# A change to a kernel

A Trainium2 kernel in Tile. Each change is traced through the code before it is run; then its result is given, and at the end why.

## The inputs

From the reference program:

~~~python
D_MODEL = 2048
BATCH = 1
SEQ = 256
DEPTH = 1
MEM_LEN = 256
CONV_WIDTH = 1024
CONV_K = 31
SSM_WIDTH = 1024
SSM_GROUP = 16
SSM_GROUPS = SSM_WIDTH // SSM_GROUP
SSM_STATE = 64
XA_HEADS = 4
XA_HEAD_DIM = D_MODEL // XA_HEADS
D_FF = 5632
FFN_K = 3
EPS = 1e-6
DT_MIN = 1e-3
DT_MAX = 1e-1
IN_COLS = 2 * CONV_WIDTH + SSM_WIDTH + 2 * D_MODEL
kernel_name = "griffin_gated_conformer_s5_hybrid"
_drawn_inputs = setup_inputs
def setup_inputs(seed: int = 0) -> dict:
    key = jax.random.key(seed)
    ks = iter(jax.random.split(key, 40))
    def nrm(shape, scale):
        return jax.random.normal(next(ks), shape, jnp.float32) * scale
    def gain(shape):
        return 1.0 + nrm(shape, 0.02)
    L = DEPTH
    n = jnp.arange(SSM_STATE, dtype=jnp.float32)
    a_re = -0.5 + nrm((L, SSM_GROUPS, SSM_STATE), 0.01)
    a_im = math.pi * n[None, None, :] + nrm((L, SSM_GROUPS, SSM_STATE), 0.01)
    log_dt = jax.random.uniform(next(ks), (L, SSM_GROUPS), jnp.float32,
                                math.log(DT_MIN), math.log(DT_MAX))
    return {
        "x": nrm((BATCH, SEQ, D_MODEL), 1.0),
        "mem": nrm((BATCH, MEM_LEN, D_MODEL), 1.0),
        "mix_norm_g": gain((L, D_MODEL)),
        "w_in": nrm((L, D_MODEL, IN_COLS), D_MODEL ** -0.5),
        "conv_dw_w": nrm((L, CONV_K, CONV_WIDTH), CONV_K ** -0.5),
        "conv_dw_b": nrm((L, CONV_WIDTH), 0.02),
        "conv_ln_g": gain((L, CONV_WIDTH)),
        "conv_ln_b": nrm((L, CONV_WIDTH), 0.02),
        "conv_w_pw": nrm((L, CONV_WIDTH, D_MODEL), CONV_WIDTH ** -0.5),
        "ssm_a_re": a_re,
        "ssm_a_im": a_im,
        "ssm_log_dt": log_dt,
        "ssm_b_re": nrm((L, SSM_GROUPS, SSM_STATE, SSM_GROUP), (2 * SSM_GROUP) ** -0.5),
        "ssm_b_im": nrm((L, SSM_GROUPS, SSM_STATE, SSM_GROUP), (2 * SSM_GROUP) ** -0.5),
        "ssm_c_re": nrm((L, SSM_GROUPS, SSM_GROUP, SSM_STATE), SSM_STATE ** -0.5),
        "ssm_c_im": nrm((L, SSM_GROUPS, SSM_GROUP, SSM_STATE), SSM_STATE ** -0.5),
        "ssm_d": nrm((L, SSM_WIDTH), 1.0),
        "ssm_w_glu": nrm((L, SSM_WIDTH, 2 * D_MODEL), SSM_WIDTH ** -0.5),
        "w_out": nrm((L, D_MODEL, D_MODEL), D_MODEL ** -0.5),
        "xa_norm_g": gain((L, D_MODEL)),
        "mem_norm_g": gain((L, D_MODEL)),
        "xa_w_q": nrm((L, D_MODEL, D_MODEL), D_MODEL ** -0.5),
        "xa_w_kv": nrm((L, D_MODEL, 2 * D_MODEL), D_MODEL ** -0.5),
        "xa_w_o": nrm((L, D_MODEL, D_MODEL), D_MODEL ** -0.5),
        "ffn_norm_g": gain((L, D_MODEL)),
        "ffn_w_up": nrm((L, D_MODEL, 2 * D_FF), D_MODEL ** -0.5),
        "ffn_dw_w": nrm((L, FFN_K, 2 * D_FF), FFN_K ** -0.5),
        "ffn_w_down": nrm((L, D_FF, D_MODEL), D_FF ** -0.5),
        "final_norm_g": gain((D_MODEL,)),
    }
def setup_inputs(seed=0):
    import zlib
    import numpy as np
    out = dict(_drawn_inputs(seed))
    spreads = {}
    factors = {'mix_norm_g': 5.92,
     'conv_dw_b': 4.057,
     'conv_ln_g': 6.924,
     'conv_ln_b': 8.0,
     'ssm_a_re': 8.0,
     'ssm_a_im': 3.495,
     'ssm_log_dt': 3.572,
     'ssm_b_re': 4.967,
     'ssm_b_im': 4.943,
     'ssm_c_re': 4.972,
     'ssm_c_im': 4.917,
     'xa_norm_g': 8.0,
     'mem_norm_g': 8.0,
     'ffn_norm_g': 3.976,
     'final_norm_g': 2.733}
    for name, (base, spread) in spreads.items():
        noise = np.random.default_rng([zlib.crc32(name.encode()), seed]).standard_normal(out[name].shape)
        drawn = base * np.exp(spread * noise) if base else spread * noise
        out[name] = __import__('jax').numpy.asarray(drawn.astype(out[name].dtype))
    for name, factor in factors.items():
        out[name] = (out[name] * factor).astype(out[name].dtype)
    return out
~~~

## The kernel

This version passes the check below.

~~~python
import math
from contextlib import ExitStack
import concourse.bass as bass
import concourse.tile as tile
from concourse import mybir
from concourse._compat import with_exitstack
F32 = mybir.dt.float32
F32R = mybir.dt.float32r
AF = mybir.ActivationFunctionType
ALU = mybir.AluOpType
AX = mybir.AxisListType
PSUM = bass.MemoryType.PSUM
DRAM = bass.MemoryType.DRAM
D = 2048
T = 256
EPS = 1e-6
MAGIC = 12582912.0
TWO_PI = 6.2831850
C1 = 6.28125
C2 = 0.0019353071795864769
PAIRS = (range(0, 6), range(6, 11))
XSCALE = 1.0 / math.sqrt(512.0)
PC = {}
_o = 0
for _n, _w in (("mix_g", 16), ("xa_g", 16), ("mem_g", 16), ("ffn_g", 16), ("fin_g", 16),
               ("cdw", 248), ("cdb", 8), ("lng", 8), ("lnb", 8), ("sd", 8),
               ("a_re", 32), ("a_im", 32), ("ldt", 32), ("fdw", 264)):
    PC[_n] = (_o, _o + _w)
    _o += _w
PCOLS = _o
CCOLS = 128 + 128 + 64
class Body:
    AHEAD = 2
    RAW = 3
    ROOM = 1.5
    def __init__(self, ctx, tc, i, out):
        self.ctx, self.tc, self.i, self.out = ctx, tc, i, out
        nc = self.nc = tc.nc
        self.const = ctx.enter_context(tc.tile_pool(name="const", bufs=1))
        self.wp = ctx.enter_context(tc.tile_pool(name="wp", bufs=1))
        self.xa = ctx.enter_context(tc.tile_pool(name="xa", bufs=1))
        self.sp = ctx.enter_context(tc.tile_pool(name="sp", bufs=1))
        self.mmp = ctx.enter_context(tc.tile_pool(name="mmp", bufs=2, space=PSUM))
        self.axp = ctx.enter_context(tc.tile_pool(name="axp", bufs=4, space=PSUM))
        self.dp = ctx.enter_context(tc.tile_pool(name="dp", bufs=1, space=DRAM))
        self.bg, self.later = [], []
        self.slot = self.loaded = self.prepped = 0
        self.raws, self.split = {}, {}
        self.spare = 0.0
        self.n = 0
        self.plan = self.order()
    def order(self):
        o = []
        def g(w, blocks, kqs):
            o.extend((w, nb, kq) for nb in blocks for kq in kqs)
        k4, k2 = range(4), range(2)
        g("w_in", (4, 5, 2, 0, 3, 1, *range(6, 14)), k4)
        g("xa_w_kv", range(8), k4)
        g("conv_w_pw", range(4), k2)
        for b in range(4):
            g("ssm_w_glu", (4 + b, b), k2)
        g("w_out", range(4), k4)
        g("xa_w_q", range(4), k4)
        g("xa_w_o", (0, 1), range(3))
        g("xa_w_o", (0, 1), (3,))
        g("xa_w_o", (2, 3), k4)
        for pairs in PAIRS:
            for q in pairs:
                g("ffn_w_up", (q, 11 + q), k4)
            g("ffn_w_down", range(4), pairs)
        return o
    def nm(self, s):
        self.n += 1
        return f"{s}_{self.n}"
    def st(self, shape=(128, 4, 256), dt=F32, tag="st", bufs=3):
        return self.sp.tile(list(shape), dt, tag=tag, name=self.nm(tag), bufs=bufs)
    def xc(self):
        return self.st(tag="xc", bufs=2)
    def aux(self):
        return self.axp.tile([128, 512], F32, tag="aux", name=self.nm("aux"))
    def par(self, name, j=0, n=1):
        a = PC[name][0] + j
        return self.prm[:, a:a + n]
    def setup(self):
        nc = self.nc
        self.cst = self.const.tile([128, CCOLS], F32, name="cst")
        self.prm = self.const.tile([128, PCOLS], F32, name="prm")
        self.col = self.const.tile([128, 4], F32, name="col")
        self.ident = self.cst[:, 0:128]
        self.ones = self.cst[:, 128:256]
        self.tv = self.cst[:, 256:320]
        nc.vector.memset(self.col[:, 0:1], EPS)
        nc.vector.memset(self.col[:, 1:2], math.pi / 2)
        self.epsc = self.col[:, 0:1]
        self.hpic = self.col[:, 1:2]
        nc.scalar.activation(self.col[:, 2:3], self.col[:, 0:1], AF.Tanh)
    def defer(self, k, fn, us=0.0):
        self.later.append((self.slot + k, us, fn))
    def spread(self, gen, cost, until):
        self.bg.append([gen, cost, until, 0.0, 0])
        return gen
    def step(self, b):
        try:
            c = next(b[0])
            if c < 0:
                b[4] = self.slot - c
                return 0.0
            b[1] -= c
            b[3] -= c
            return c
        except StopIteration:
            self.bg.remove(b)
            return 0.0
    def pump(self):
        self.spare = min(self.spare, 0.0) + self.ROOM
        for x in [x for x in self.later if x[0] <= self.slot]:
            self.later.remove(x)
            self.spare -= x[1]
            x[2]()
        for b in list(self.bg):
            b[3] += max(b[1], 0.5) / max(1, b[2] - self.slot)
        for b in list(self.bg):
            while b in self.bg and b[3] > 0 and b[4] <= self.slot and self.spare > 0:
                self.spare -= self.step(b)
        self.slot += 1
    def drain(self, g):
        for b in list(self.bg):
            if b[0] is g:
                while b in self.bg:
                    self.step(b)
    def load(self, n):
        while self.loaded < min(n, len(self.plan)):
            w, nb, kq = self.plan[self.loaded]
            raw = self.wp.tile([128, 4, 512], F32, tag="raw", name=self.nm("raw"), bufs=self.RAW)
            if self.loaded == 0:
                for h in range(2):
                    self.nc.sync.dma_start(out=raw[:, 2 * h:2 * h + 2, :], in_=self.i[w][nb, kq][:, 2 * h:2 * h + 2, :])
            else:
                self.nc.sync.dma_start(out=raw, in_=self.i[w][nb, kq])
            self.raws[self.loaded] = raw
            self.loaded += 1
    def prep(self, upto):
        nc = self.nc
        while self.prepped <= upto and self.prepped < 2 * len(self.plan):
            s = self.prepped
            i, h = divmod(s, 2)
            if h == 0:
                self.load(i + self.RAW)
            hi, lo = (self.wp.tile([128, 2, 512], F32R, tag=t, name=self.nm(t), bufs=self.AHEAD + 1) for t in ("hi", "lo"))
            src = self.raws[i][:, 2 * h:2 * h + 2, :]
            nc.scalar.copy(hi, src)
            nc.vector.tensor_sub(lo, src, hi.bitcast(F32))
            self.split[s] = hi, lo
            if h == 1:
                del self.raws[i]
            self.prepped += 1
    def piece(self, w, nb, kq):
        for h in range(2):
            assert self.plan[self.slot // 2] == (w, nb, kq) and self.slot % 2 == h
            self.prep(self.slot + self.AHEAD)
            hi, lo = self.split.pop(self.slot)
            for k in range(2):
                yield 2 * h + k, hi[:, k, :], lo[:, k, :]
            self.pump()
    def mm_piece(self, ps, w, nb, kq, xh, xl, first, last):
        nc = self.nc
        for kt, wh, wl in self.piece(w, nb, kq):
            for ct in range(4):
                o = ps[:, ct // 2, (ct % 2) * 256:(ct % 2) * 256 + 256]
                c = slice(ct * 128, ct * 128 + 128)
                st = first and kt == 0 and ct % 2 == 0
                nc.tensor.matmul(o, wh[:, c], xh[:, kt, :], start=st, stop=False, skip_group_check=True)
                nc.tensor.matmul(o, wh[:, c], xl[:, kt, :], start=False, stop=False, skip_group_check=True)
            for ct in range(4):
                o = ps[:, ct // 2, (ct % 2) * 256:(ct % 2) * 256 + 256]
                c = slice(ct * 128, ct * 128 + 128)
                nc.tensor.matmul(o, wl[:, c], xh[:, kt, :], start=False, stop=last and kt == 3, skip_group_check=True)
    def mm_tile(self):
        return self.mmp.tile([128, 2, 512], F32, tag="mm", name=self.nm("mm"))
    def gemm(self, w, nb, xs, kqs=None, after=None):
        ps = self.mm_tile()
        kqs = list(range(len(xs))) if kqs is None else kqs
        for n, kq in enumerate(kqs):
            self.mm_piece(ps, w, nb, kq, xs[n][0], xs[n][1], n == 0, n == len(kqs) - 1)
            if after is not None:
                after(n)
        return ps.rearrange("p a (b t) -> p (a b) t", b=2)
    def gemm_tok(self, w, nb, xs):
        nc = self.nc
        ps = self.mm_tile()
        for n, (xh, xl) in enumerate(xs):
            for kt, wh, wl in self.piece(w, nb, n):
                for mt in range(2):
                    m = slice(mt * 128, mt * 128 + 128)
                    st = n == 0 and kt == 0
                    nc.tensor.matmul(ps[:, mt, :], xh[:, kt, m], wh, start=st, stop=False)
                    nc.tensor.matmul(ps[:, mt, :], xl[:, kt, m], wh, start=False, stop=False)
                for mt in range(2):
                    m = slice(mt * 128, mt * 128 + 128)
                    nc.tensor.matmul(ps[:, mt, :], xh[:, kt, m], wl, start=False, stop=n == len(xs) - 1 and kt == 3)
        return ps
    def split_tiles(self, pool, tag, c, bufs=1):
        return tuple(pool.tile([128, 4, 256], F32R, tag=f"{tag}{x}{c}", name=self.nm(tag + x), bufs=bufs)
                     for x in "hl")
    def norm_split(self, src, gname, c, hi, lo):
        nc = self.nc
        for j in range(4):
            nc.scalar.activation(hi[:, j, :], src[:, j, :], AF.Copy, scale=self.par(gname, 4 * c + j))
        for j in range(4):
            nc.vector.scalar_tensor_tensor(out=lo[:, j, :], in0=src[:, j, :], scalar=self.par(gname, 4 * c + j),
                                           in1=hi[:, j, :].bitcast(F32), op0=ALU.mult, op1=ALU.subtract)
        self.spare -= 1.6
    def plain_split(self, src, hi, lo):
        self.nc.scalar.copy(hi, src)
        self.nc.vector.tensor_sub(lo, src, hi.bitcast(F32))
        self.spare -= 1.1
    def sq_acc(self, src, acc, first):
        nc = self.nc
        if first:
            nc.scalar.activation(acc, src, AF.Square)
        else:
            sq = self.st()
            nc.scalar.activation(sq, src, AF.Square)
            self.defer(1, lambda: nc.vector.tensor_add(acc, acc, sq), 1.1)
    def acc_tile(self):
        return self.sp.tile([128, 4, 256], F32, tag="acc", name=self.nm("acc"), bufs=1)
    def rs_tile(self):
        return self.sp.tile([128, 256], F32, tag="rs", name=self.nm("rs"), bufs=3)
    def fold(self, acc):
        nc = self.nc
        nc.vector.tensor_add(acc[:, 0:2, :], acc[:, 0:2, :], acc[:, 2:4, :])
        nc.vector.tensor_add(acc[:, 0, :], acc[:, 0, :], acc[:, 1, :])
        return acc[:, 0, :]
    def colsum(self, s):
        ps = self.aux()
        self.nc.tensor.matmul(ps[:, 0:256], self.ones, s, start=True, stop=True)
        return ps[:, 0:256]
    def root(self, ps, n, rs):
        nc = self.nc
        sd = self.rs_tile()
        nc.scalar.activation(sd, ps, AF.Sqrt, scale=1.0 / n, bias=self.epsc)
        nc.vector.reciprocal(rs, sd)
    def rs_later(self, acc, n, at):
        rs = self.rs_tile()
        box = []
        self.defer(at[0], lambda: self.fold(acc), 1.0)
        self.defer(at[1], lambda: box.append(self.colsum(acc[:, 0, :])))
        self.defer(at[2], lambda: self.root(box[0], n, rs), 1.7)
        return rs
    def bc4(self, rs):
        return rs.unsqueeze(1).to_broadcast([128, 4, 256])
    def scaled(self, out, ps, rs):
        self.nc.vector.tensor_tensor(out=out, in0=ps, in1=self.bc4(rs), op=ALU.mult)
        self.spare -= 1.2
    def store(self, dst, src, k=1):
        self.defer(k, lambda: self.nc.sync.dma_start(out=dst, in_=src))
    def ssm_prep(self, P):
        nc, par = self.nc, self.par
        v = nc.vector
        W = P.tile([128, 32, 32], F32, tag="co", name="ssw", bufs=1)
        k = [0]
        def new():
            k[0] += 1
            return W[:, k[0] - 1, :]
        def new4():
            k[0] += 4
            return W[:, k[0] - 4:k[0], :]
        ar, dt, va, th, f, t0, t1 = (new() for _ in range(7))
        ai = par("a_im", 0, 32)
        nc.scalar.activation(dt, par("ldt", 0, 32), AF.Exp)
        v.tensor_scalar(ar, par("a_re", 0, 32), -1e-4, None, ALU.min)
        yield -1
        v.tensor_mul(va, dt, ar)
        v.tensor_mul(th, dt, ai)
        v.tensor_scalar(t0, th, 1.0 / (2 * math.pi), MAGIC, ALU.mult, ALU.add)
        v.tensor_scalar(t0, t0, MAGIC, None, ALU.subtract)
        v.scalar_tensor_tensor(out=t1, in0=t0, scalar=-C1, in1=th, op0=ALU.mult, op1=ALU.add)
        v.scalar_tensor_tensor(out=t1, in0=t0, scalar=-C2, in1=t1, op0=ALU.mult, op1=ALU.add)
        v.tensor_scalar(f, t1, 1.0 / (2 * math.pi), None, ALU.mult)
        yield 0.8
        fk = P.tile([128, 4, 32], F32, name="fk")
        mg = P.tile([128, 4, 32], F32, name="mg")
        vk, rk = new4(), new4()
        for q in range(4):
            v.tensor_scalar(fk[:, q, :], f, float(q + 1), None, ALU.mult)
            v.tensor_scalar(vk[:, q, :], va, float(q + 1), None, ALU.mult)
        v.tensor_scalar(rk, fk, MAGIC, MAGIC, ALU.add, ALU.subtract)
        v.tensor_sub(fk, fk, rk)
        yield 1.0
        yield -1
        th2, sh = new(), new()
        sn, cs = new4(), new4()
        nc.scalar.activation(mg, vk, AF.Exp)
        nc.scalar.activation(th2, va, AF.Tanh, scale=0.5)
        nc.scalar.activation(sh, fk[:, 0, :], AF.Sin, scale=TWO_PI / 2)
        nc.scalar.activation(sn, fk, AF.Sin, scale=TWO_PI)
        nc.scalar.activation(cs, fk, AF.Abs)
        nc.scalar.activation(cs, cs, AF.Sin, scale=-TWO_PI, bias=self.hpic)
        yield -2
        v.tensor_mul(sn, sn, mg)
        v.tensor_mul(cs, cs, mg)
        self.r4, self.f4 = mg[:, 3, :], fk[:, 3, :]
        nr, den, zr, zi = (new() for _ in range(4))
        v.tensor_scalar(t0, th2, -1.0, 1.0, ALU.mult, ALU.add)
        v.reciprocal(t0, t0)
        v.tensor_mul(t0, t0, th2)
        v.tensor_mul(t1, sh, sh)
        v.tensor_mul(t1, t1, mg[:, 0, :])
        v.tensor_sub(nr, t0, t1)
        v.tensor_scalar(nr, nr, 2.0, None, ALU.mult)
        yield 1.3
        ni = sn[:, 0, :]
        v.tensor_mul(den, ar, ar)
        v.tensor_mul(t0, ai, ai)
        v.tensor_add(den, den, t0)
        v.reciprocal(den, den)
        v.tensor_mul(t0, nr, ar)
        v.tensor_mul(t1, ni, ai)
        v.tensor_add(t0, t0, t1)
        v.tensor_mul(zr, t0, den)
        v.tensor_mul(t0, ni, ar)
        v.tensor_mul(t1, nr, ai)
        v.tensor_sub(t0, t0, t1)
        v.tensor_mul(zi, t0, den)
        yield 1.5
        self.apr, self.api, self.apn = (P.tile([128, 32, 3], F32, name=x) for x in ("apr", "api", "apn"))
        self.zpr, self.zpi = (P.tile([128, 32, 5], F32, name=x) for x in ("zpr", "zpi"))
        for q in range(3):
            v.tensor_copy(self.apr[:, :, 2 - q], cs[:, q, :])
            v.tensor_copy(self.api[:, :, 2 - q], sn[:, q, :])
        v.tensor_scalar(self.apn, self.api, -1.0, None, ALU.mult)
        v.tensor_copy(self.zpr[:, :, 0], zr)
        v.tensor_copy(self.zpi[:, :, 0], zi)
        yield 1.0
        for q in range(4):
            a, b = cs[:, q, :], sn[:, q, :]
            v.tensor_mul(t0, zr, a)
            v.tensor_mul(t1, zi, b)
            v.tensor_sub(self.zpr[:, :, q + 1], t0, t1)
            v.tensor_mul(t0, zr, b)
            v.tensor_mul(t1, zi, a)
            v.tensor_add(self.zpi[:, :, q + 1], t0, t1)
            yield 0.7
    def ssm_tiles(self, P):
        nc = self.nc
        self.bp = P.tile([128, 2, 4, 4, 32], F32, name="bp")
        self.ca = [P.tile([128, 2, 4, 5, 32], F32, name=f"ca{x}") for x in range(2)]
        self.tp = [P.tile([128, 4, 4, 32], F32, name=f"tp{x}") for x in range(2)]
        self.xx = P.tile([128, 2, 4, 64], F32, name="xx")
        self.rr = P.tile([128, 4, 64], F32, name="rr")
        for t in [self.bp, self.xx, self.rr] + self.ca + self.tp:
            nc.gpsimd.memset(t, 0.0)
    def ssm(self, P):
        nc = self.nc
        v = nc.vector
        B4 = [128, 4, 64]
        raws, bt = {}, {}
        def load(b):
            raws[b] = P.tile([128, 4, 4, 16], F32, tag="bcraw", name=self.nm("bcraw"), bufs=2)
            nc.sync.dma_start(out=raws[b], in_=self.i["bc"][b])
        def prod(b, pw, x, n):
            m = P.tile([128, 4, 5, 16], F32, tag="cm", name=self.nm("cm"), bufs=2)
            o = m[:, :, 0:n, :]
            v.tensor_tensor(out=o, in0=pw[:, 4 * b:4 * b + 4, :].unsqueeze(3).to_broadcast([128, 4, n, 16]),
                            in1=x.unsqueeze(2).to_broadcast([128, 4, n, 16]), op=ALU.mult)
            return o
        def put(dst, x, y, f):
            for g in range(2):
                h = slice(64 * g, 64 * g + 64)
                f(dst[h, :, :, 16 * g:16 * g + 16], x[h], y[h])
        def setup_b(b):
            br, bi = raws[b][:, 0], raws[b][:, 1]
            for g in range(2):
                h = slice(64 * g, 64 * g + 64)
                nc.scalar.copy(self.bp[h, 0, :, 3, 16 * g:16 * g + 16], br[h])
                nc.scalar.mul(self.bp[h, 1, :, 3, 16 * g:16 * g + 16], bi[h], -1.0)
            put(self.bp[:, 0, :, 0:3], prod(b, self.apr, br, 3), prod(b, self.api, bi, 3), v.tensor_sub)
            yield 1.1
            put(self.bp[:, 1, :, 0:3], prod(b, self.apn, br, 3), prod(b, self.apr, bi, 3), v.tensor_sub)
            yield 1.1
        def setup_c(b):
            cr, ci = raws[b][:, 2], raws[b][:, 3]
            ca = self.ca[b % 2]
            x, y = prod(b, self.zpr, cr, 5), prod(b, self.zpi, ci, 5)
            yield 0.8
            put(ca[:, 0], x, y, v.tensor_sub)
            yield 0.8
            x, y = prod(b, self.zpr, ci, 5), prod(b, self.zpi, cr, 5)
            yield 0.8
            put(ca[:, 1], x, y, v.tensor_add)
            yield 0.8
        def turn_b(b):
            ps = [self.aux() for _ in range(2)]
            for ri in range(2):
                for p in range(4):
                    nc.tensor.transpose(ps[ri][:, p * 128:p * 128 + 128], self.bp[:, ri, p].rearrange("p i c -> p (i c)"), self.ident)
            yield -1
            bt[b] = P.tile([128, 2, 4, 128], F32, tag="bt", name=self.nm("bt"), bufs=1)
            for ri in range(2):
                nc.scalar.copy(bt[b][:, ri], ps[ri].rearrange("p (q s) -> p q s", q=4))
        def direct(b):
            ca, tp = self.ca[b % 2], self.tp[b % 2]
            ps = self.aux()
            for p in range(4):
                for ri in range(2):
                    nc.tensor.matmul(ps[:, p * 32:p * 32 + 32], self.bp[:, ri, p].rearrange("p i c -> p (i c)"),
                                     ca[:, ri, p, 0, :], start=ri == 0, stop=ri == 1)
            yield -1
            gs = P.tile([128, 4, 32], F32, tag="gs", name=self.nm("gs"), bufs=2)
            nc.scalar.copy(gs, ps[:, 0:128].rearrange("p (q c) -> p q c", q=4))
            yield -1
            for j in range(4):
                nc.sync.dma_start(out=tp[0:32 * (j + 1), :, j, :], in_=gs[32 * (3 - j):128, :, :])
        load(0)
        load(1)
        yield -3
        yield from setup_b(0)
        yield from setup_c(0)
        yield -1
        yield from turn_b(0)
        yield from direct(0)
        for b in range(8):
            p4 = slice(4 * b, 4 * b + 4)
            nxt = b + 1 < 8
            ph, rd = (P.tile(B4, F32, tag=t, name=self.nm(t), bufs=1) for t in ("ph", "rd"))
            sn, cs = (P.tile(B4, F32, tag=t, name=self.nm(t), bufs=1) for t in ("tsn", "tcs"))
            v.tensor_tensor(out=ph, in0=self.tv.unsqueeze(1).to_broadcast(B4),
                            in1=self.f4[:, p4].unsqueeze(2).to_broadcast(B4), op=ALU.mult)
            v.tensor_scalar(rd, ph, MAGIC, MAGIC, ALU.add, ALU.subtract)
            v.tensor_sub(ph, ph, rd)
            yield 0.9
            if nxt:
                yield from setup_b(b + 1)
            nc.scalar.activation(sn, ph, AF.Sin, scale=TWO_PI)
            nc.scalar.activation(rd, ph, AF.Abs)
            nc.scalar.activation(cs, rd, AF.Sin, scale=-TWO_PI, bias=self.hpic)
            nc.scalar.copy(self.rr[:, :, 1:64], self.r4[:, p4].unsqueeze(2).to_broadcast([128, 4, 63]))
            bu = self.aux()
            for ri in range(2):
                for p in range(4):
                    o = ri * 256 + p * 64
                    nc.tensor.matmul(bu[:, o:o + 64], bt[b][:, ri, p, :], self.up[:, 4 * b + p, :], start=True, stop=True)
            yield -2
            bu2 = bu.rearrange("p (r t) -> p r t", r=2)
            csb = cs.rearrange("p q t -> p (q t)").unsqueeze(1).to_broadcast([128, 2, 256])
            snb = sn.rearrange("p q t -> p (q t)").unsqueeze(1).to_broadcast([128, 2, 256])
            t1, t2, bb, ww = (P.tile([128, 2, 256], F32, tag=t, name=self.nm(t), bufs=1) for t in ("t1", "t2", "bb", "ww"))
            v.tensor_mul(t1, bu2, csb)
            v.tensor_mul(t2, bu2, snb)
            yield 1.3
            v.tensor_sub(bb[:, 0], t1[:, 0], t2[:, 1])
            v.tensor_add(bb[:, 1], t1[:, 1], t2[:, 0])
            yield 0.7
            rf = self.rr.rearrange("p q t -> p (q t)")
            for ri in range(2):
                v.tensor_tensor_scan(ww[:, ri], rf, bb[:, ri], 0.0, ALU.mult, ALU.add)
            yield 1.2
            if nxt:
                yield from turn_b(b + 1)
            v.tensor_mul(t1, ww, csb)
            v.tensor_mul(t2, ww, snb)
            yield 1.2
            q4 = lambda x: x.rearrange("p (q t) -> p q t", q=4)[:, :, 0:63]
            v.tensor_add(self.xx[:, 0, :, 1:64], q4(t1[:, 0]), q4(t2[:, 1]))
            v.tensor_sub(self.xx[:, 1, :, 1:64], q4(t1[:, 1]), q4(t2[:, 0]))
            yield 0.7
            if nxt:
                yield from setup_c(b + 1)
            else:
                yield -1
            ca, tp = self.ca[b % 2], self.tp[b % 2]
            yps = self.aux()
            for p in range(4):
                o = yps[:, p * 64:p * 64 + 64]
                nc.tensor.matmul(o, tp[:, p].rearrange("p j c -> p (j c)"), self.up[:, 4 * b + p, :], start=True, stop=False)
                for ri in range(2):
                    nc.tensor.matmul(o, ca[:, ri, p, 1:5, :].rearrange("p j c -> p (j c)"), self.xx[:, ri, p, :], start=False, stop=ri == 1)
            yield -1
            ys = P.tile(B4, F32, tag="ys", name=self.nm("ys"), bufs=2)
            nc.scalar.copy(ys, yps[:, 0:256].rearrange("p (q t) -> p q t", q=4))
            yield -1
            for j in range(4):
                nc.sync.dma_start(out=self.yd[b, :, j, :].rearrange("(q c) t -> c q t", q=4), in_=ys[32 * j:32 * j + 32])
            if nxt:
                yield from direct(b + 1)
                if b + 2 < 8:
                    load(b + 2)
    def gelu(self, P):
        nc = self.nc
        gh = P.tile([128, 8, 256], F32R, tag="h", name="gh", bufs=1)
        gl = P.tile([128, 8, 256], F32R, tag="co", name="gl", bufs=1)
        self.gs = [(gh[:, 4 * c:4 * c + 4, :], gl[:, 4 * c:4 * c + 4, :]) for c in range(2)]
        for c in range(2):
            u, y = self.xc(), self.xc()
            nc.sync.dma_start(out=u, in_=self.ud[512 * c:512 * c + 512].rearrange("(k p) i t -> p k (i t)", p=128))
            nc.sync.dma_start(out=y, in_=self.yd[4 * c:4 * c + 4].rearrange("k p i t -> p k (i t)"))
            yield -2
            for k in range(4):
                nc.vector.scalar_tensor_tensor(out=y[:, k, :], in0=u[:, k, :], scalar=self.par("sd", 4 * c + k), in1=y[:, k, :],
                                               op0=ALU.mult, op1=ALU.add)
            yield 1.6
            for k in range(4):
                nc.scalar.activation(u[:, k, :].rearrange("p (t i) -> p i t", i=4),
                                     y[:, k, :].rearrange("p (i t) -> p i t", i=4), AF.Gelu_apprx_tanh)
            nc.scalar.copy(self.gs[c][0], u)
            yield -1
            nc.vector.tensor_sub(self.gs[c][1], u, self.gs[c][0].bitcast(F32))
            yield 1.2
    def conv(self, P):
        nc = self.nc
        v = nc.vector
        co = P.tile([128, 8, 256], F32, tag="co", name="co", bufs=1)
        for k in range(8):
            for j in range(31):
                w = self.cw[:, k * 31 + j:k * 31 + j + 1]
                if j == 0:
                    v.tensor_scalar(co[:, k, :], self.h[:, k, 0:256], w, self.par("cdb", k), ALU.mult, ALU.add)
                else:
                    v.scalar_tensor_tensor(out=co[:, k, :], in0=self.h[:, k, j:j + 256], scalar=w, in1=co[:, k, :],
                                           op0=ALU.mult, op1=ALU.add)
                yield 0.4
        t = self.st()
        v.tensor_add(t, co[:, 0:4, :], co[:, 4:8, :])
        yield 1.1
        s = self.fold(t)
        yield 1.0
        yield -1
        ps = self.colsum(s)
        yield -1
        mb = self.rs_tile()
        nc.scalar.mul(mb, ps, 1.0 / 1024)
        yield -1
        sq = []
        for c in range(2):
            x = co[:, 4 * c:4 * c + 4, :]
            v.tensor_sub(x, x, self.bc4(mb))
            yield 1.1
            yield -1
            sq.append(self.st())
            nc.scalar.activation(sq[c], x, AF.Square)
        yield -1
        v.tensor_add(sq[0], sq[0], sq[1])
        yield 1.1
        s = self.fold(sq[0])
        yield 1.0
        yield -1
        ps = self.colsum(s)
        yield -1
        rs = self.rs_tile()
        self.root(ps, 1024, rs)
        yield 1.7
        ch = P.tile([128, 8, 256], F32R, tag="ch", name="ch", bufs=1)
        cl = P.tile([128, 8, 256], F32R, tag="cl", name="cl", bufs=1)
        self.cs = [(ch[:, 4 * c:4 * c + 4, :], cl[:, 4 * c:4 * c + 4, :]) for c in range(2)]
        for c in range(2):
            x = co[:, 4 * c:4 * c + 4, :]
            v.tensor_mul(x, x, self.bc4(rs))
            yield 1.1
            t = self.st()
            for k in range(4):
                nc.scalar.activation(t[:, k, :], x[:, k, :], AF.Silu, scale=self.par("lng", 4 * c + k),
                                     bias=self.par("lnb", 4 * c + k))
            nc.scalar.copy(self.cs[c][0], t)
            yield -1
            v.tensor_sub(self.cs[c][1], t, self.cs[c][0].bitcast(F32))
            yield 1.1
    def mix(self):
        nc, i = self.nc, self.i
        v = nc.vector
        with self.tc.tile_pool(name="p1", bufs=1) as P:
            ng = PC["cdw"][0]
            nc.sync.dma_start(out=self.prm[:, 0:ng], in_=i["prm"][:, 0:ng])
            xs, xr = [], []
            acc = self.acc_tile()
            def load_x(c):
                x = self.xc() if c < 2 else self.st()
                nc.sync.dma_start(out=x, in_=i["x"][:, 4 * c:4 * c + 4, :])
                xr.append(x)
            def split_x(c):
                xs.append(self.split_tiles(self.xa, "a", c))
                self.norm_split(xr[c], "mix_g", c, *xs[c])
            load_x(0)
            self.load(1)
            load_x(1)
            self.load(2)
            load_x(2)
            nc.sync.dma_start(out=self.cst, in_=i["cst"])
            load_x(3)
            split_x(0)
            self.prep(1)
            nc.sync.dma_start(out=self.prm[:, ng:], in_=i["prm"][:, ng:])
            self.sq_acc(xr[0], acc, True)
            split_x(1)
            self.ssm_tiles(P)
            h = self.h = P.tile([128, 8, 286], F32, tag="h", name="h", bufs=1)
            nc.gpsimd.memset(h[:, :, 0:30], 0.0)
            def first(n):
                if n == 0:
                    self.sq_acc(xr[1], acc, False)
                    split_x(2)
                if n == 1:
                    self.sq_acc(xr[2], acc, False)
                    split_x(3)
                    self.sq_acc(xr[3], acc, False)
                    self.rs_at = self.rs_later(acc, D, (2, 3, 3))
            self.cw = P.tile([128, 248], F32, name="cw")
            self.up = P.tile([128, 32, 64], F32, name="up")
            ud = self.ud = self.dp.tile([1024, 4, 64], F32, name="ud")
            self.yd = self.dp.tile([8, 128, 4, 64], F32, name="yd")
            rs1 = P.tile([128, 256], F32, name="rs1")
            def put_u(b, ub):
                db = ud[512 * b:512 * b + 512]
                self.store(db.rearrange("(k p) i t -> p k (i t)", p=128), ub)
                for q in range(4):
                    self.store(self.up[32 * q:32 * q + 32, 16 * b:16 * b + 16, :], db[:, q, :].rearrange("(q c) t -> c q t", c=32), 4)
            for b in range(2):
                ps = self.gemm("w_in", 4 + b, xs, range(4), after=first if b == 0 else None)
                if b == 0:
                    v.tensor_copy(rs1, self.rs_at)
                    v.tensor_scalar(self.cw, self.par("cdw", 0, 248), 0.5, None, ALU.mult)
                    prep = self.spread(self.ssm_prep(P), 9.0, 18)
                ub = self.st()
                for k in range(4):
                    v.tensor_tensor(out=ub[:, k, :].rearrange("p (i t) -> p t i", i=4),
                                    in0=ps[:, k, :].rearrange("p (t i) -> p t i", i=4),
                                    in1=rs1.rearrange("p (t i) -> p t i", i=4), op=ALU.mult)
                self.spare -= 1.6
                put_u(b, ub)
            ssm = None
            for b in range(2):
                ps = self.gemm("w_in", 2 + b, xs)
                if b == 0:
                    self.drain(prep)
                    ssm = self.spread(self.ssm(P), 96.0, 176)
                th = self.st()
                self.scaled(th, ps, rs1)
                nc.scalar.activation(th, th, AF.Tanh, scale=0.5)
                ps = self.gemm("w_in", b, xs)
                a = self.st()
                self.scaled(a, ps, rs1)
                v.scalar_tensor_tensor(out=h[:, 4 * b:4 * b + 4, 30:286], in0=th, scalar=1.0, in1=a, op0=ALU.add, op1=ALU.mult)
                self.spare -= 1.1
            conv = self.spread(self.conv(P), 114.0, 166)
            gd = self.dp.tile([8, 128, 1024], F32, name="gd")
            ms, mr = [], []
            def load_m(c):
                mr.append(self.xc())
                nc.sync.dma_start(out=mr[c], in_=i["mem"][:, 4 * c:4 * c + 4, :])
            def split_m(c):
                ms.append(self.split_tiles(self.xa, "a", c))
                self.norm_split(mr[c], "mem_g", c, *ms[c])
                self.sq_acc(mr[c], macc, c == 0)
                if c + 2 < 4:
                    self.defer(1, lambda: load_m(c + 2))
            macc = self.acc_tile()
            for b in range(8):
                if b == 7:
                    load_m(0)
                    load_m(1)
                ps = self.gemm("w_in", 6 + b, xs, after=(lambda n: split_m(n - 1) if n else None) if b == 7 else None)
                g = self.st()
                self.scaled(g, ps, rs1)
                nc.scalar.activation(g, g, AF.Tanh, scale=0.5)
                self.store(gd[b], g.rearrange("p k t -> p (k t)"))
            self.kd = self.dp.tile([4, 128, 1024], F32, name="kd")
            self.vd = self.dp.tile([4, 128, 1024], F32, name="vd")
            rsc = P.tile([128, 4], F32, name="rsc")
            box = []
            def mem_cols():
                pc = self.aux()
                for mt in range(2):
                    nc.tensor.matmul(pc[:, 2 * mt:2 * mt + 2], macc[:, 0, mt * 128:mt * 128 + 128], self.ones[:, 0:2], start=True, stop=True)
                box.append(pc)
            def mem_root():
                nc.scalar.activation(rsc, box[0][:, 0:4], AF.Sqrt, scale=1.0 / D, bias=self.epsc)
                v.reciprocal(rsc, rsc)
            def mem_last(n):
                if n == 0:
                    split_m(3)
                    box2.append(self.rs_later(macc, D, (2, 3, 4)))
                    self.defer(3, mem_cols)
                    self.defer(4, mem_root)
            box2 = []
            for b in range(4):
                ps = self.gemm("xa_w_kv", b, ms, range(4), after=mem_last if b == 0 else None)
                t = self.st()
                self.scaled(t, ps, box2[0])
                self.store(self.kd[b], t.rearrange("p k t -> p (k t)"))
            for b in range(4):
                ps = self.gemm_tok("xa_w_kv", 4 + b, ms)
                t = self.st([128, 2, 512])
                for mt in range(2):
                    nc.scalar.activation(t[:, mt, :], ps[:, mt, :], AF.Copy, scale=rsc[:, 2 * mt:2 * mt + 1])
                self.store(self.vd[b], t.rearrange("p k t -> p (k t)"))
            self.drain(conv)
            gelu = self.spread(self.gelu(P), 6.0, 190)
            def load_g(b):
                g = P.tile([128, 4, 256], F32, tag="gt", name=self.nm("gt"), bufs=1)
                nc.sync.dma_start(out=g, in_=gd[b].rearrange("p (k t) -> p k t", k=4))
                return g
            ts = []
            g = load_g(0)
            for b in range(4):
                ps = self.gemm("conv_w_pw", b, self.cs)
                t = self.xa.tile([128, 4, 256], F32, tag=f"al{b}", name=self.nm("t1"), bufs=1)
                v.scalar_tensor_tensor(out=t, in0=g, scalar=1.0, in1=ps, op0=ALU.add, op1=ALU.mult)
                self.spare -= 1.2
                ts.append(t)
                g = load_g(b + 1)
            self.drain(ssm)
            self.drain(gelu)
            self.m = []
            for b in range(4):
                ps = self.gemm("ssm_w_glu", 4 + b, self.gs)
                tg = self.st()
                nc.scalar.activation(tg, ps, AF.Tanh, scale=0.5)
                ps = self.gemm("ssm_w_glu", b, self.gs)
                v.scalar_tensor_tensor(out=tg, in0=tg, scalar=1.0, in1=ps, op0=ALU.add, op1=ALU.mult)
                v.scalar_tensor_tensor(out=tg, in0=g, scalar=1.0, in1=tg, op0=ALU.add, op1=ALU.mult)
                v.scalar_tensor_tensor(out=tg, in0=ts[b], scalar=2.0, in1=tg, op0=ALU.mult, op1=ALU.add)
                self.spare -= 3.5
                if b < 3:
                    g = load_g(5 + b)
                hl = self.split_tiles(self.xa, "a", b)
                self.plain_split(tg, *hl)
                self.m.append(hl)
    def resid(self, b, gname, acc, hl):
        x = self.res[:, 4 * b:4 * b + 4, :]
        if hl is not None:
            self.norm_split(x, gname, b, *hl)
        self.sq_acc(x, acc, b == 0)
    def attend(self, A, xs, rs):
        nc = self.nc
        v = nc.vector
        kv, qs, sm, os_, pts, pvs = {}, {}, {}, {}, {}, {}
        def t4(tag, dt=F32R, shape=(128, 4, 256), bufs=2):
            return A.tile(list(shape), dt, tag=tag, name=self.nm(tag), bufs=bufs)
        def load(h):
            k = self.xc()
            nc.sync.dma_start(out=k, in_=self.kd[h].rearrange("p (k t) -> p k t", k=4))
            kv[h] = t4("kh"), t4("kl")
            self.defer(2, lambda: self.plain_split(k, *kv[h]))
        def loadv(h):
            x = self.xc()
            nc.sync.dma_start(out=x, in_=self.vd[h].rearrange("p (k t) -> p k t", k=4))
            hl = t4("vh", bufs=1), t4("vl", bufs=1)
            self.defer(2, lambda: self.plain_split(x, *hl))
            kv[h] += tuple(y.rearrange("p a t -> p (a t)").rearrange("p (m n) -> p m n", m=2) for y in hl)
        def query(h, after=None):
            ps = self.gemm("xa_w_q", h, xs, after=after)
            q = self.st()
            self.scaled(q, ps, rs)
            qs[h] = t4("qh"), t4("ql")
            self.plain_split(q, *qs[h])
        def score(h):
            kh, kl = kv[h][:2]
            qh, ql = qs[h]
            ps = self.aux()
            for tt in range(2):
                s = slice(tt * 128, tt * 128 + 128)
                for kt in range(4):
                    o = ps[:, tt * 256:tt * 256 + 256]
                    nc.tensor.matmul(o, qh[:, kt, s], kh[:, kt, :], start=kt == 0 and tt == 0, stop=False, skip_group_check=True)
                    nc.tensor.matmul(o, qh[:, kt, s], kl[:, kt, :], start=False, stop=False, skip_group_check=True)
                    nc.tensor.matmul(o, ql[:, kt, s], kh[:, kt, :], start=False, stop=kt == 3, skip_group_check=True)
            sm[h] = ps
        def soft1(h):
            ps = sm[h]
            c = A.tile([128, 8], F32, tag="cc", name=self.nm("cc"), bufs=2)
            v.tensor_reduce(c[:, 0:2], ps.rearrange("p (a m) -> p a m", a=2), AX.X, ALU.max)
            v.tensor_scalar(c[:, 2:4], c[:, 0:2], -XSCALE, None, ALU.mult)
            p = t4("p", F32, (128, 2, 256), 1)
            for tt in range(2):
                nc.scalar.activation(p[:, tt, :], ps[:, tt * 256:tt * 256 + 256], AF.Exp, scale=XSCALE,
                                     bias=c[:, 2 + tt:3 + tt], accum_out=c[:, 4 + tt:5 + tt])
            sm[h] = p, c
        def soft2(h):
            p, c = sm[h]
            v.reciprocal(c[:, 6:8], c[:, 4:6])
            for tt in range(2):
                v.tensor_scalar(p[:, tt, :], p[:, tt, :], c[:, 6 + tt:7 + tt], None, ALU.mult)
        def turn(h):
            pt = pts[h] = self.aux()
            for mt in range(2):
                for tt in range(2):
                    o = mt * 256 + tt * 128
                    nc.tensor.transpose(pt[:, o:o + 128], sm[h][0][:, tt, mt * 128:mt * 128 + 128], self.ident)
        def psplit(h):
            ph, pl = (t4(x, shape=(128, 2, 256), bufs=1) for x in ("pth", "ptl"))
            self.plain_split(pts[h].rearrange("p (a t) -> p a t", a=2), ph, pl)
            pts[h] = ph, pl
        def mixv(h):
            vh, vl = kv[h][2:]
            ph, pl = pts[h]
            pvs[h] = [self.aux(), self.aux()]
            for half in range(2):
                ps = pvs[h][half]
                for hh in range(2):
                    ht = half * 2 + hh
                    s = slice(ht * 128, ht * 128 + 128)
                    o = ps[:, hh * 256:hh * 256 + 256]
                    for mt in range(2):
                        nc.tensor.matmul(o, vh[:, mt, s], ph[:, mt, :], start=mt == 0 and hh == 0, stop=False, skip_group_check=True)
                        nc.tensor.matmul(o, vh[:, mt, s], pl[:, mt, :], start=False, stop=False, skip_group_check=True)
                        nc.tensor.matmul(o, vl[:, mt, s], ph[:, mt, :], start=False, stop=mt == 1, skip_group_check=True)
        def osplit(h):
            os_[h] = self.split_tiles(self.xa, "a", h)
            for half in range(2):
                self.plain_split(pvs[h][half].rearrange("p (a t) -> p a t", a=2), os_[h][0][:, 2 * half:2 * half + 2, :],
                                 os_[h][1][:, 2 * half:2 * half + 2, :])
        def head(h, at):
            self.defer(1, lambda: loadv(h))
            for k, fn, us in zip(at, (score, soft1, soft2, turn, psplit, mixv, osplit), (0, 0.8, 0.6, 0, 0, 0, 0)):
                self.defer(k, lambda fn=fn: fn(h), us)
        w = "xa_w_o"
        pss = {}
        def outp(b, kq):
            if kq == 0:
                pss[b] = self.mm_tile()
            self.mm_piece(pss[b], w, b, kq, os_[kq][0], os_[kq][1], kq == 0, kq == 3)
            if kq == 3:
                done(b, pss[b].rearrange("p a (b t) -> p (a b) t", b=2))
        acc = self.acc_tile()
        xs2 = []
        def done(b, ps):
            x = self.res[:, 4 * b:4 * b + 4, :]
            v.tensor_add(x, ps, x)
            self.spare -= 1.2
            hl = self.split_tiles(self.xb, "b", b)
            xs2.append(hl)
            self.resid(b, "ffn_g", acc, hl)
        def nxt(h):
            def f(n):
                if n == 1:
                    load(h)
            return f
        slow = (2, 4, 5, 6, 7, 8, 10)
        load(0)
        for h in range(4):
            query(h, nxt(h + 1) if h < 3 else None)
            head(h, slow if h < 3 else (1, 2, 3, 4, 5, 7, 8))
        for b in (0, 1):
            for k in range(3):
                outp(b, k)
        outp(0, 3)
        outp(1, 3)
        for b in (2, 3):
            for k in range(4):
                outp(b, k)
        return xs2, self.rs_later(acc, D, (2, 3, 4))
    def ffn(self, F, xs, rs):
        nc = self.nc
        v = nc.vector
        buf = [[F.tile([128, 4, 258], F32, name=f"up{a}{b}") for b in range(2)] for a in range(2)]
        for a in buf:
            for t in a:
                nc.gpsimd.memset(t[:, :, 0:2], 0.0)
        def taps(c, u, s, q, ks):
            for k in ks:
                for tap in (1, 2):
                    v.scalar_tensor_tensor(out=c[:, k, :], in0=u[:, k, tap:tap + 256], scalar=self.par("fdw", (44 * s + 4 * q + k) * 3 + tap),
                                           in1=c[:, k, :], op0=ALU.mult, op1=ALU.add)
        def gate(cv, hl):
            v.tensor_mul(cv[1], cv[0], cv[1])
            self.plain_split(cv[1], *hl)
        acc = self.acc_tile()
        for pairs in PAIRS:
            act = []
            for q in pairs:
                cv = []
                for s in range(2):
                    ps = self.gemm("ffn_w_up", 11 * s + q, xs)
                    u = buf[s][q % 2]
                    self.scaled(u[:, :, 2:258], ps, rs)
                    c = F.tile([128, 4, 256], F32, tag=f"cv{s}", name=self.nm("cv"), bufs=2)
                    for k in range(4):
                        nc.scalar.activation(c[:, k, :], u[:, k, 0:256], AF.Copy, scale=self.par("fdw", (44 * s + 4 * q + k) * 3))
                    self.defer(1, lambda c=c, u=u, s=s, q=q: taps(c, u, s, q, (0, 1)), 1.6)
                    self.defer(2, lambda c=c, u=u, s=s, q=q: taps(c, u, s, q, (2, 3)), 1.6)
                    cv.append(c)
                n = len(act)
                hl = self.split_tiles(self.xa, "a", n) if n < 4 else self.split_tiles(F, "f", n)
                self.defer(3, lambda c=cv[0]: nc.scalar.activation(c, c, AF.Silu))
                self.defer(4, lambda cv=cv, hl=hl: gate(cv, hl), 1.2)
                act.append(hl)
            last = pairs[-1] == 10
            for b in range(4):
                ps = self.gemm("ffn_w_down", b, act, list(pairs))
                x = self.res[:, 4 * b:4 * b + 4, :]
                v.tensor_add(x, ps, x)
                self.spare -= 1.2
                if last:
                    self.resid(b, None, acc, None)
                    for k in range(4):
                        nc.scalar.activation(x[:, k, :], x[:, k, :], AF.Copy, scale=self.par("fin_g", 4 * b + k))
        while self.later:
            self.slot += 1
            self.pump()
        s = self.fold(acc)
        rs = self.rs_tile()
        self.root(self.colsum(s), D, rs)
        for b in range(4):
            x = self.res[:, 4 * b:4 * b + 4, :]
            v.tensor_mul(x, x, self.bc4(rs))
            nc.sync.dma_start(out=self.out[:, 4 * b:4 * b + 4, :], in_=x)
    def run(self):
        with self.tc.manual_schedule():
            self.whole()
    def whole(self):
        nc, i = self.nc, self.i
        v = nc.vector
        self.setup()
        self.mix()
        with self.tc.tile_pool(name="p2", bufs=1) as P2:
            self.res = P2.tile([128, 16, 256], F32, name="res")
            self.xb = P2
            acc = self.acc_tile()
            xs = []
            for b in range(4):
                x0 = self.xc()
                nc.sync.dma_start(out=x0, in_=i["x"][:, 4 * b:4 * b + 4, :])
                ps = self.gemm("w_out", b, self.m)
                x = self.res[:, 4 * b:4 * b + 4, :]
                v.scalar_tensor_tensor(out=x, in0=ps, scalar=0.25, in1=x0, op0=ALU.mult, op1=ALU.add)
                self.spare -= 1.2
                hl = self.split_tiles(P2, "b", b)
                self.resid(b, "xa_g", acc, hl)
                xs.append(hl)
            rs = self.rs_later(acc, D, (2, 3, 4))
            with self.tc.tile_pool(name="pa", bufs=1) as A:
                xs, rs = self.attend(A, xs, rs)
            with self.tc.tile_pool(name="pf", bufs=1) as F:
                self.ffn(F, xs, rs)
@with_exitstack
def trunk_kernel(ctx: ExitStack, tc: tile.TileContext, ins, out):
    Body(ctx, tc, ins, out).run()
def _pieces(w):
    import numpy as np
    k, n = w.shape
    return np.ascontiguousarray(w.reshape(k // 512, 4, 128, n // 512, 512).transpose(3, 0, 2, 1, 4))
def _cols(a):
    a = a.reshape(-1, a.shape[-1])
    return a.reshape(a.shape[0], -1, 128).transpose(2, 1, 0).reshape(128, -1)
def _layout(inputs):
    import numpy as np
    z = {k: np.asarray(v) for k, v in inputs.items()}
    d = {}
    for k in ("w_in", "conv_w_pw", "ssm_w_glu", "w_out", "xa_w_q", "xa_w_kv", "xa_w_o", "ffn_w_up", "ffn_w_down"):
        d[k] = _pieces(z[k][0])
    for k in ("x", "mem"):
        d[k] = np.ascontiguousarray(z[k][0].T.reshape(16, 128, 256).transpose(1, 0, 2))
    def pairs(a):
        return a.reshape(32, 128).T
    ldt = np.repeat(z["ssm_log_dt"][0][:, None], 64, axis=1)
    d["prm"] = np.ascontiguousarray(np.concatenate([
        _cols(z["mix_norm_g"]), _cols(z["xa_norm_g"]), _cols(z["mem_norm_g"]), _cols(z["ffn_norm_g"]), _cols(z["final_norm_g"][None]),
        _cols(z["conv_dw_w"][0]), _cols(z["conv_dw_b"]), _cols(z["conv_ln_g"]), _cols(z["conv_ln_b"]), _cols(z["ssm_d"]),
        pairs(z["ssm_a_re"][0]), pairs(z["ssm_a_im"][0]), pairs(ldt), _cols(z["ffn_dw_w"][0])], axis=1))
    bc = []
    for k in ("ssm_b_re", "ssm_b_im", "ssm_c_re", "ssm_c_im"):
        a = z[k][0]
        if k[4] == "c":
            a = a.transpose(0, 2, 1)
        bc.append(a.reshape(8, 4, 128, 16))
    d["bc"] = np.ascontiguousarray(np.stack(bc).transpose(1, 3, 0, 2, 4))
    cst = np.zeros((128, CCOLS), np.float32)
    cst[:, 0:128] = np.eye(128)
    cst[:, 128:256] = 1.0
    cst[:, 256:320] = np.arange(64) - 32
    d["cst"] = cst
    return d
def kernel(**inputs):
    import numpy as np
    import concourse.bacc as bacc
    from concourse.bass_utils import run_bass_kernel_spmd
    d = _layout(inputs)
    nc = bacc.Bacc("TRN2", target_bir_lowering=False, num_devices=1)
    arrays, ins = {}, {}
    for k, a in d.items():
        arrays[f"in_{k}_dram"] = a
        ins[k] = nc.dram_tensor(f"in_{k}_dram", a.shape, mybir.dt.from_np(a.dtype), kind="ExternalInput").ap()
    out = nc.dram_tensor("out_dram", (128, 16, 256), F32, kind="ExternalOutput").ap()
    with tile.TileContext(nc) as tc:
        trunk_kernel(tc, ins, out)
    r = run_bass_kernel_spmd(nc, [arrays], core_ids=[0])
    o = r.results[0]["out_dram"]
    return np.ascontiguousarray(o.transpose(2, 1, 0).reshape(1, 256, 2048))
~~~

## The check

Each version is built for the chip and then run in the instruction-level simulator with its race detector on. The run must end, and the outputs must be finite and agree with the reference within bounds. A version can fail by a data race, a semaphore race, a deadlock, NaN or inf, wrong values, a read of memory that it has not written, or a refusal by the build. The simulator fills memory that was never written with NaN and refuses most reads of bytes that still belong to an earlier tile. Tile gives a tile its slot at its first write; tiles of one tag take their slots in the order in which the code first writes them, while other ready work may be reordered; a deadlock over slots is found when the kernel is built.

## Change 1, to the kernel above

~~~diff
--- before.py
+++ after.py
@@ -32,7 +32,7 @@
 class Body:
     AHEAD = 2
     RAW = 3
-    ROOM = 1.5
+    ROOM = 1.9
     def __init__(self, ctx, tc, i, out):
         self.ctx, self.tc, self.i, self.out = ctx, tc, i, out
         nc = self.nc = tc.nc
@@ -119,7 +119,7 @@
             x[2]()
         for b in list(self.bg):
             b[3] += max(b[1], 0.5) / max(1, b[2] - self.slot)
-        for b in list(self.bg):
+        for b in sorted(self.bg, key=lambda b: b[2]):
             while b in self.bg and b[3] > 0 and b[4] <= self.slot and self.spare > 0:
                 self.spare -= self.step(b)
         self.slot += 1
@@ -640,7 +640,7 @@
                 self.scaled(a, ps, rs1)
                 v.scalar_tensor_tensor(out=h[:, 4 * b:4 * b + 4, 30:286], in0=th, scalar=1.0, in1=a, op0=ALU.add, op1=ALU.mult)
                 self.spare -= 1.1
-            conv = self.spread(self.conv(P), 114.0, 166)
+            conv = self.spread(self.conv(P), 114.0, 158)
             gd = self.dp.tile([8, 128, 1024], F32, name="gd")
             ms, mr = [], []
             def load_m(c):
~~~

### Trace

1. Hunk 1 raises `ROOM` from 1.5 to 1.9, the amount `pump` adds to `spare` per slot. Hunk 2 steps the background generators by ascending `b[2]` (their `until`) instead of in spread order. Hunk 3 moves conv's `until` from 166 to 158. Shapes, tags and tile sizes stay. What moves is when the pieces of `ssm_prep`, `ssm`, `conv` and `gelu` are emitted, and so the live ranges in `aux`, `st`, `rs`, `xc`, `co`, `h`.

2. Slot numbers. A piece takes two slots and a four-piece gemm takes 8. `w_in` covers 0 to 111, `xa_w_kv` 112 to 175, `conv_w_pw` 176 to 191. `ssm` is spread at 24, `conv` at 48, `gelu` at 176. With the sort, conv (158) precedes ssm (176), which precedes gelu (190). The sort builds a new list, so `self.bg.remove(b)` inside `step` is safe.

3. Do generators depend on each other's order? `self.drain(prep)` finishes `ssm_prep` before ssm exists, so `apr`, `zpr`, `r4` and `f4` are written. The `co` tag passes from `ssw` to conv's `co`, whose first write follows that drain, then to `gl` after `self.drain(conv)`. `gh` takes the `h` slot after conv's last read of `self.h`. These orders are fixed by drains, not by the budget.

4. One dependency has no drain: gelu loads `self.yd[4 * c:4 * c + 4]`, which ssm stores. `self.drain(ssm)` comes only after slot 191. Could ssm, now second, still lack blocks 4 to 7 when gelu reads them?

5. Costs. Conv totals 99.2 for the taps plus about 12.5. Ssm costs about 11.4 per block, about 91 in all against an estimate of 96. Conv's pace is 114/110 = 1.04 per slot, ssm's is 96/152 = 0.63. Together 1.67, plus 1.2 per 8 slots for `scaled`, is 1.82, under 1.9.

6. The tight stretch is slots 106 to 118: four `norm_split` calls at 1.6, three adds at 1.1, fold 1.0, root 1.7. Capacity left is about 9, conv wants about 12, so ssm gets almost nothing and lags about 8. Conv catches up first, so ssm's lag near 144 is about 11. From 144 `gemm_tok` charges nothing and the lag shrinks a little. Near slot 156 conv is finished and ssm has about 16 real units left, under one and a half blocks.

7. The waits bound a block at full speed to about 11 or 12 slots (`yield -2` plus several `yield -1`). That puts ssm's last `yd` store near 173 to 176. Gelu's first load at 176 needs blocks 0 to 3 only, long done. Its second load follows -2, 1.6, -1 and 1.2 at a pace near 0.43 to 0.5 per slot, so near 183. The margin is several slots, and ssm also goes first in each pump. The question closes by estimate, not by a drain.

8. PSUM `aux`, four buffers: at slot 117 the deferred `colsum` and `mem_cols` hold two until 118. Ssm holds at most two, in `turn_b`, even if starved. `bu` is read before `turn_b` starts. Total four. Conv's `colsum` tiles come only after 99 units, near slot 144 or later, so they do not meet those two.

9. `st`, three buffers: conv holds at most `sq[0]` and `sq[1]`, and the main path one tile until its store one slot later. That is three. The `sq_acc` users near 108 to 114 precede conv's statistics. No held tile needs a fourth slot.

10. `rs`, three buffers: `box2[0]` is last read at the fourth K block near 144. Conv's `mb` is about there or later. Even on overlap, `mb` plus it is two, and later `sd`, `rs` plus it is three, as `mb` has had its last read. `xc` is used by `load_m` up to about 114, then by gelu with two tiles per round, then by the residual path after the gelu drain.

11. Conv's input: both halves of `h` are written before conv is spread at 48, and `self.cw` near slot 8. `self.cs` is assigned before `conv_w_pw`, since `self.drain(conv)` stands there. Tile derives semaphores from the emitted order, so moved instructions get their waits anew.

12. Forecast: the riskiest access is gelu's `self.yd[4:8]` read with no drain before it. It is covered because ssm's share plus all spare room after conv ends puts its last store before about slot 180, ahead of the read. Slot counts fit at every overlap. The version is expected to pass, with residual doubt on the hand-estimated pace.

Verdict before the run: it passes the check (chance of passing: 84 in 100).

### Result

The version produced NaN or inf.

~~~text
NonfiniteError: yd_153 has 32768 nan elements, 25%
~~~

## Trying a fix

The message counts 32768 NaN elements of `yd_153` as 25%, so its base is 131072: four blocks of 128 by 256, the size of gelu's second read, `self.yd[4 * c:4 * c + 4]` with `c` = 1. One block is missing. `ssm` stores blocks in ascending order, so it is block 7. That load was emitted before the last `yd` stores, and Tile cannot make a read wait for a write emitted later. Step 4 asked this question; step 7 answered it wrongly by estimate. `self.drain(ssm)` stands only after the four `conv_w_pw` gemms. The likely trigger is the `sorted` line, which serves conv before `ssm`, with 158 and the larger `ROOM`. A repair must tie the read to the end of `ssm`; retuning the pace would only move the estimate.

~~~diff
--- before.py
+++ after.py
@@ -486,5 +486,5 @@
                 if b + 2 < 8:
                     load(b + 2)
-    def gelu(self, P):
+    def gelu(self, P, ssm):
         nc = self.nc
         gh = P.tile([128, 8, 256], F32R, tag="h", name="gh", bufs=1)
@@ -492,4 +492,6 @@
         self.gs = [(gh[:, 4 * c:4 * c + 4, :], gl[:, 4 * c:4 * c + 4, :]) for c in range(2)]
         for c in range(2):
+            while c and any(b[0] is ssm for b in self.bg):
+                yield -1
             u, y = self.xc(), self.xc()
             nc.sync.dma_start(out=u, in_=self.ud[512 * c:512 * c + 512].rearrange("(k p) i t -> p k (i t)", p=128))
@@ -694,5 +696,5 @@
                 self.store(self.vd[b], t.rearrange("p k t -> p (k t)"))
             self.drain(conv)
-            gelu = self.spread(self.gelu(P), 6.0, 190)
+            gelu = self.spread(self.gelu(P, ssm), 6.0, 190)
             def load_g(b):
                 g = P.tile([128, 4, 256], F32, tag="gt", name=self.nm("gt"), bufs=1)
~~~

`ssm` leaves `self.bg` only after its block 7 stores are emitted, so the second read now follows them and Tile adds the wait. Each `yield -1` returns control until the next slot, and `self.drain(ssm)` precedes `self.drain(gelu)`, so the loop cannot spin forever. Gelu's second half may come later, but still before `ssm_w_glu` and the next `xc` users. No tile is added. The residual risk is a later fault that the NaN stop hid. Chance of passing: 92 in 100.

The patched version passed the check.

The run confirms that the second `yd` read was emitted too early. The size in the message did not single that read out, since the read at `c` = 0 covers as many elements; that a guard on `c` = 1 alone was enough does. The patch cures it: block 7's stores come first and Tile adds the wait; it was not run on a chip. All three hunks stay; gelu's second half may only start later. "A repair must tie the read to the end of `ssm`" is too narrow: a count of stored blocks would also serve. The read at `c` = 0 remains unguarded.

## Why change 1 failed

The deciding rule comes from the Tile model: a read is made to wait only for writes emitted before it. Before the change only pacing kept the `yd` stores ahead of this load: `ssm` stood before `conv` in `self.bg` and took `spare` first.

On a chip (not run) the load would also be issued without those stores before it, and would take old DRAM bytes. That is harm, not only an objection of the checker.

The trace in hindsight. Step 7's "That puts ssm's last `yd` store near 173 to 176" rests on step 6's guessed backlog of 16 units at slot 156, which was never run through `pump`. Step 7's "The margin is several slots" is false: block 7's stores were emitted after the second load. Step 5's 1.82 under 1.9 adds average paces and ignores that `min(self.spare, 0.0)` discards what a slot leaves unused while a generator waits. It does not show that `ssm` keeps pace. Exactly where the estimate lost its slots, and which hunk alone would have been enough, is not pinned.

"ssm also goes first in each pump" does not order the read: a waiting `ssm`, or one whose credit is spent, is passed over, and `gelu` may proceed. Step 12's "It is covered" repeats the estimate as a fact. The patched version asks whether `ssm` is still in `self.bg`, so this read no longer depends on any pace.

To carry over. When a change alters the budget or priority of interleaved generators, list every buffer that a generator or the main path writes and another of them reads, and establish that the write is emitted first: by program order, a drain or a progress test, or by stepping the emission itself. A hand-estimated margin of a few slots does not close such a read.
